# A change to a kernel

A Trainium2 kernel in Tile for eight cores. Each change is traced through the code before it is run; then its result is given, and at the end why.

## The inputs

From the reference program:

~~~python
D_MODEL = 2048
BATCH = 1
SEQ = 512
DEPTH = 1
CTX_LEN = 256
GRID_W = 64
D_MIX = D_MODEL
W_CONV = D_MIX // 2
W_LRU = D_MIX - W_CONV
N_CONV_GROUPS = 16
N_LRU_HEADS = 16
LRU_HEAD_DIM = W_LRU // N_LRU_HEADS
CONV_A_WIDTH = 3
CONV_A_LEFT = 1
CONV_B_WIDTH = 4
CONV_B_LEFT = 2
LRU_C = 8.0
N_DIR = 2
D_IN_PROJ = 4 * W_CONV + 2 * W_LRU
EPS = 1e-6
kernel_name = "hybrid_conv_rglru_parallel_heads_dit"
_drawn_inputs = setup_float32
def setup_float32(seed: int = 0) -> dict:
    key = jax.random.key(0)
    ks = jax.random.split(key, 20)
    f = jnp.float32
    nrm = lambda k, s, sc: jax.random.normal(k, s, f) * sc
    a0 = jax.random.uniform(ks[17], (DEPTH, N_DIR, W_LRU), f, 0.9, 0.999)
    s = a0 ** (1.0 / LRU_C)
    lru_lambda = jnp.log(s) - jnp.log1p(-s)
    return {
        "x": nrm(ks[0], (BATCH, SEQ, D_MODEL), 1.0),
        "c": nrm(ks[1], (BATCH, D_MODEL), 1.0),
        "ctx": nrm(ks[2], (BATCH, CTX_LEN, D_MODEL), 1.0),
        "c_ctx": nrm(ks[3], (D_MODEL,), 1.0),
        "norm_g": 1.0 + nrm(ks[4], (DEPTH, D_MODEL), 0.02),
        "w_ada": nrm(ks[5], (DEPTH, D_MODEL, 3 * D_MODEL), 0.5 * D_MODEL ** -0.5),
        "b_ada": nrm(ks[6], (DEPTH, 3 * D_MODEL), 0.02),
        "w_in": nrm(ks[7], (DEPTH, D_MODEL, D_IN_PROJ), D_MODEL ** -0.5),
        "w_conv_a": nrm(ks[8], (DEPTH, CONV_A_WIDTH, W_CONV), CONV_A_WIDTH ** -0.5),
        "w_conv_b": nrm(ks[9], (DEPTH, CONV_B_WIDTH, W_LRU), CONV_B_WIDTH ** -0.5),
        "b_conv_b": nrm(ks[10], (DEPTH, W_LRU), 0.02),
        "lru_wa": nrm(ks[11], (DEPTH, N_DIR, N_LRU_HEADS, LRU_HEAD_DIM, LRU_HEAD_DIM), LRU_HEAD_DIM ** -0.5),
        "lru_ba": nrm(ks[12], (DEPTH, N_DIR, W_LRU), 0.02),
        "lru_wx": nrm(ks[13], (DEPTH, N_DIR, N_LRU_HEADS, LRU_HEAD_DIM, LRU_HEAD_DIM), LRU_HEAD_DIM ** -0.5),
        "lru_bx": nrm(ks[14], (DEPTH, N_DIR, W_LRU), 0.02),
        "lru_lambda": lru_lambda,
        "w_out": nrm(ks[15], (DEPTH, D_MIX, D_MODEL), D_MIX ** -0.5),
        "final_g": 1.0 + nrm(ks[16], (D_MODEL,), 0.02),
    }
def setup_float32(seed=0):
    import zlib
    import numpy as np
    out = dict(_drawn_inputs(seed))
    spreads = {}
    factors = {'norm_g': 5.216,
     'lru_ba': 200.0,
     'lru_bx': 200.0,
     'final_g': 22.976,
     'ctx': 48.584,
     'c_ctx': 64.0,
     'b_conv_b': 64.0,
     'lru_lambda': 24.328,
     'w_conv_b': 7.345,
     'lru_wa': 8.0,
     'lru_wx': 8.0}
    for name, (base, spread) in spreads.items():
        noise = np.random.default_rng([zlib.crc32(name.encode()), seed]).standard_normal(out[name].shape)
        drawn = base * np.exp(spread * noise) if base else spread * noise
        out[name] = __import__('jax').numpy.asarray(drawn.astype(out[name].dtype))
    for name, factor in factors.items():
        out[name] = (out[name] * factor).astype(out[name].dtype)
    return out
def setup_inputs():
    return {k: jnp.asarray(v).astype(jnp.bfloat16) for k, v in setup_float32(0).items()}
~~~

## The kernel

This version passes the check below. Lines that stand in the diff are not repeated here, as marked.

~~~python
import concourse.bass as bass
from concourse import mybir
from concourse.libnrt import CoreAddress, get_dma_mask_from_physical, logical_to_physical_core_id
from concourse.masks import make_identity
from concourse.replica_groups import get_cc_xor_peer_info
BF = mybir.dt.bfloat16
F32 = mybir.dt.float32
ACT = mybir.ActivationFunctionType
ALU = mybir.AluOpType
ALL = ("core_a", "core_b", "hbm")
COLS = ("hbm", "core_a", "core_b")
GROUPS = [list(range(8))]
EPS = 1e-6
POOL = [mybir.EngineType.Pool]
def input_shard_spec():
    return {
        "x": (None, None, "hbm"),
        "ctx": (None, None, "hbm"),
        "norm_g": (None, COLS),
        "w_in": (None, "hbm", None),
        "w_conv_a": (None, None, ALL),
        "w_conv_b": (None, None, ALL),
        "b_conv_b": (None, ALL),
        "lru_wa": (None, None, ALL, None, None),
        "lru_wx": (None, None, ALL, None, None),
        "lru_ba": (None, None, ALL),
        "lru_bx": (None, None, ALL),
        "lru_lambda": (None, None, ALL),
        "w_out": (None, None, COLS),
        "final_g": (COLS,),
    }
def physical(arm, rank):
    return logical_to_physical_core_id(arm.logical - arm.logical % 8 + rank, arm.node_id_4)
def kernel(tc, ins, outs):
    nc = tc.nc
    out = outs[0]
    with (
        tc.sbuf_pool(name="sb", bufs=1) as sb,
        tc.psum_pool(name="ps", bufs=1) as ps,
        tc.manual_schedule(),
    ):
        V, A, G, T = nc.vector, nc.scalar, nc.gpsimd, nc.tensor
        dma = nc.sync.dma_start
        def after(inst, other):
            tc.add_manual_dep(
                inst.ins, other.ins.name, mybir.DependencyInfo(mybir.DependencyClass.Sync, mybir.DependencyReason.DATA), reason="pace the loads"
            )
            return inst
        xt = [sb.tile([128, 1024], BF, name=f"xt{i}") for i in range(6)]
        crow = sb.tile([128, 2, 16], BF, name="crow")
        def xload(i):
            src = ins["x"][0, 128 * i : 128 * i + 128, :] if i < 4 else ins["ctx"][0, 128 * i - 512 : 128 * i - 384, :]
            return dma(out=xt[i][:], in_=src)
        wssf = sb.tile([128, 16, 2, 129], F32, name="wss")
        wss = wssf[:].bitcast(BF)
        rfinf = wssf[:].rearrange("p k s c -> p (k s) c")
        rfin = rfinf.bitcast(BF)
        rss = sb.tile([128, 6], F32, name="rss")
        allS = sb.tile([128, 8, 4], F32, name="allS")
        allH = sb.tile([128, 8, 4], F32, name="allH")
        rv_ = {s: sb.tile([128, 512], BF, name=f"rv{s}") for s in range(6)}
        rvc = sb.tile([128, 256], BF, name="rvc")
# ... lines 63 to 78 stand in the diff
        pidT = T.partition_id()
        own = (pidT % 2) * 128
        oth = 128 - own
        colT = (pidT // 2) * 256
        pidV = V.partition_id()
        halfV = pidV % 2
        colV = halfV * 8 + (pidV // 2) * 2
        with tc.collective(
            replica_groups=GROUPS,
# ... lines 88 to 99 stand in the diff
                    cc.remote_dma(dst, src, remote_sem=cc.sems[sem], pid=peer.peer_pid, routing_id=peer.peer_routing_id, dma_engine_mask=peer.peer_dma_mask)
                cc.wait_inc(cc.sems[sem], 16, acquire=[dst])
            def allgather(dst, src, sem):
                inc = cc.remote_dma_broadcast_einops(dst, src, remote_sem=cc.sems[sem], repeat="R p f -> S p R f")
# ... lines 104 to 113 stand in the diff
            vc = sb.tile([128, 259], BF, name="vc")
            G.memset(vl[:], 0.0)
            G.memset(vc[:], 0.0)
            onesp = sb.tile([128, 67], F32, name="onesp")
            G.memset(onesp[:], 0.0)
            G.memset(onesp[:, 2:66], 1.0)
# ... lines 120 to 191 stand in the diff
            half = lambda t: t[:].rearrange("p (j h) f -> p j h f", h=2)[:, :, bass.ds(halfV, 1), :].rearrange("p j h f -> p j (h f)")
            V.tensor_copy(sown[:], half(allS))
            sq3 = sumsq(3)
            pair_send(rss[:, 0:4], ss[:, 0:4], 0)
            scl = lambda t, k, v: t[:, k // 2, (k % 2) * 2 + v : (k % 2) * 2 + v + 1]
            hT = sb.tile([128, 8, 512], BF, name="hT")
            hT2 = sb.tile([128, 8, 512], BF, name="hT2")
            hTc = sb.tile([128, 8, 256], BF, name="hTc")
            for k in range(8):
                if k % 4 < 2:
# ... lines 202 to 210 stand in the diff
                p = bank(f"p{s}")
                pmm(p, s, off, hT2 if x is None else x, 0, 512, last, **kw)
                return p
# ... lines 214 to 352 stand in the diff
            qs = sb.tile([128, 512], BF, name="qs")
            av = [sb.tile([128, 768], F32, name=f"av{d}") for d in range(2)]
            tau = [sb.tile([128, 768], F32, name=f"tau{d}") for d in range(2)]
            st = [sb.tile([128, 768], BF, name=f"st{d}") for d in range(2)]
            bv = [sb.tile([128, 768], BF, name=f"bv{d}") for d in range(2)]
            ix = [sb.tile([128, 768], BF, name=f"ix{d}") for d in range(2)]
            hv = [sb.tile([128, 768], BF, name=f"hv{d}") for d in range(2)]
            def gates(lat, d):
                lo_x, n = (256, 512) if lat else (0, 256)
                for w in range(2):
                    pg = bank("pg", "A")
# ... lines 364 to 442 stand in the diff
            bg = sb.tile([128, 512], BF, name="bg")
            for t in range(2):
                puo = bank("puo")
                pmm(puo, 2, own, hT2, 256 * t, 256, last=False)
                fold(puo, rv_[2][:, hs(t)], 256)
                pbo = bank("pbo")
                pmm(pbo, 0, own, hT2, 256 * t, 256, last=False)
                fold(pbo, rv_[0][:, hs(t)], 256)
                ct = cu[:, 4 * t : 4 * t + 4, :]
                V.tensor_tensor(ct[:, :, 1:65], r4(puo[:, 0:256]), r4(cs[:, hs(t)]), op=ALU.mult)
                pz = bank("pz")
                for j in range(3):
                    T.matmul(r4(pz[:, 0:256]), dga[:, j, :], ct[:, :, j : j + 64], start=(j == 0), stop=(j == 2))
                V.tensor_mul(bg[:, hs(t)], pbo[:, 0:256], gs[:, hs(t)])
                V.tensor_mul(ya[t][:], pz[:, 0:256], bg[:, hs(t)])
                allgather(yall[0][:, :, hs(t)], ya[t][:], 13 + t)
            osbf = sb.tile([128, 4, 129], F32, name="osb")
            osb = osbf[:].bitcast(BF)
            sqo = sb.tile([128, 256], BF, name="sqo")
            po = [ps.tile([128, 256], F32, name=f"po{i}", tag="A", bufs=4) for i in range(4)]
            def out_b(i):
                T.matmul(po[i][:], ident[:], xt[i][:, bass.ds(colT, 256)], start=True, stop=False)
                for r in range(8):
                    T.matmul(po[i][:], yall[1][:, r, 128 * i : 128 * i + 128], wout[:, 8 + r, :], start=False, stop=False)
            def out_a(i):
                for r in range(8):
                    T.matmul(po[i][:], yall[0][:, r, 128 * i : 128 * i + 128], wout[:, r, :], start=False, stop=(r == 7))
            tot = sb.tile([128, 4], F32, name="tot")
            fin = [sb.tile([128, 8, 256], BF, name=f"fin{i}", tag=f"win{(4, 5, 3, 1)[i]}") for i in range(4)]
            def ship(i):
                A.activation(sqo[:], po[i][:], ACT.Square, accum_out=osbf[:, i, 128:129])
                V.tensor_mul(osb[:, i, 0:256], po[i][:], fgb[:])
                for arm in tc.SwitchCoreId(POOL, n=128):
                    me = arm.logical % 8
                    dst = physical(arm, 0)
                    addr = CoreAddress.from_physical(dst)
                    slot = (me % 2) * 4 + me // 2
                    cc.remote_dma(
                        rfinf[:, 8 * i + slot, :],
                        osbf[:, i, :],
                        remote_sem=cc.sems[15 + i],
                        pid=addr.pnc,
                        routing_id=addr.rid,
                        dma_engine_mask=get_dma_mask_from_physical(physical(arm, me), dst),
                    )
                    if me == 0:
                        total = sum(bin(get_dma_mask_from_physical(physical(arm, r), dst)).count("1") for r in range(8))
                        cc.wait_inc(cc.sems[15 + i], total, acquire=[rfinf[:, 8 * i : 8 * i + 8, :]])
            def finish(i, between=None):
                V.tensor_reduce(
                    tot[:, i : i + 1], rfinf[:, 8 * i : 8 * i + 8, 128:129].rearrange("p a b -> p (a b)"), axis=mybir.AxisListType.X, op=ALU.add
                )
                A.activation(tot[:, i : i + 1], tot[:, i : i + 1], ACT.Sqrt, scale=1.0 / 2048, bias=eps[:])
                if between is not None:
                    ship(between)
                V.reciprocal(tot[:, i : i + 1], tot[:, i : i + 1])
                for e in range(2):
                    V.tensor_scalar_mul(fin[i][:, 4 * e : 4 * e + 4, :], rfin[:, 8 * i + 4 * e : 8 * i + 4 * e + 4, 0:256], tot[:, i : i + 1])
                    dma(out=out[0, 128 * i : 128 * i + 128, 1024 * e : 1024 * e + 1024], in_=fin[i][:, 4 * e : 4 * e + 4, :].rearrange("p a b -> p (a b)"))
            out_b(0)
            out_b(1)
            out_a(0)
            ship(0)
            out_a(1)
            ship(1)
            out_b(2)
            out_a(2)
            finish(0, 2)
            out_b(3)
            out_a(3)
            finish(1, 3)
            finish(2)
            finish(3)
~~~

## The check

Each version is built for the chip and then run in the instruction-level simulator with its race detector on. The run must end, and the outputs must be finite and agree with the reference within bounds. A version can fail by a data race, a semaphore race, a deadlock, NaN or inf, wrong values, a read of memory that it has not written, or a refusal by the build. The simulator fills memory that was never written with NaN and refuses most reads of bytes that still belong to an earlier tile. Tile gives a tile its slot at its first write; tiles of one tag take their slots in the order in which the code first writes them, while other ready work may be reordered; a deadlock over slots is found when the kernel is built. The race detector takes semaphore waits and drains, with what follows from them, as order. Queue order serves between TensorE's matmuls and transposes, except in the row-tile case below; on another engine it does not order a compute instruction's write after an earlier compute instruction's read, whatever the distance. It also counts as data races, when nothing orders them, two engines on one PSUM bank and 32-partition quadrant, reads included; two matmuls from different row tiles of one tiling mode into one bank and quadrant; and two Pool instructions in which different Q7 cores both read or both write the same 16 partitions, the cores being counted from each operand's start partition. A wait on an engine's compute instruction covers its earlier compute instructions. Most reads of SBUF or PSUM bytes last written under another tensor's name are refused, padding included.

## Change 1, to the kernel above

~~~diff
--- before.py
+++ after.py
@@ -63,16 +63,21 @@
         rbias = sb.tile([128, 2], F32, name="rbias")
         yall = [sb.tile([128, 8, 512], BF, name="yall0"), sb.tile([128, 8, 512], BF, name="yall1")]
         G.memset(wssf[:, :, :, 128:129], 0.0)
+        prow = sb.tile([52, 128], BF, name="prow")
         xload(0)
         dma(out=crow[:, 0, :], in_=ins["c"][0, :].rearrange("(p k) -> p k", k=16))
-        xload(1)
+        dma(out=prow[2:50, :], in_=ins["b_ada"][0, :].rearrange("(j p) -> j p", p=128))
+        dma(out=prow[50:52, :], in_=ins["lru_lambda"][0])
+        dma(out=prow[0:2, :], in_=ins["norm_g"][0, :].rearrange("(j p) -> j p", p=128))
         dma(out=crow[:, 1, :], in_=ins["c_ctx"][:].rearrange("(p k) -> p k", k=16))
         adav = ins["w_ada"][0, :, :].rearrange("(p k) c -> p k c", k=16)
-        def adaload(eng, col, s, h):
-            return eng.dma_start(out=wss[:, 8 * h : 8 * h + 8, s, 0:256], in_=adav[:, 8 * h : 8 * h + 8, bass.ds(col + 2048 * s, 256)])
+        wgt = sb.tile([128, 16, 256], BF, name="wsc", tag="wgt")
         pidA = A.partition_id()
         colA = (pidA % 2) * 1024 + (pidA // 2) * 256
-        prow = sb.tile([50, 128], BF, name="prow")
+        for h in range(2):
+            A.dma_start(out=wgt[:, 8 * h : 8 * h + 8, :], in_=adav[:, 8 * h : 8 * h + 8, bass.ds(colA + 2048, 256)])
+        for i in range(1, 4):
+            xload(i)
         pid = nc.sync.partition_id()
         jS = pid // 2
         colS = (pid % 2) * 1024 + jS * 256
@@ -88,12 +93,7 @@
             shared_outs=[t[:] for t in (rss, allS, allH, rvc, rbias, *yall, *rv_.values(), wssf)],
             sems=20,
         ) as cc:
-            adaload(A, colA, 1, 0)
-            adaload(A, colA, 1, 1)
-            xload(2)
-            xload(3)
-            A.dma_start(out=prow[0:2, :], in_=ins["norm_g"][0, :].rearrange("(j p) -> j p", p=128))
-            A.dma_start(out=prow[2:50, :], in_=ins["b_ada"][0, :].rearrange("(j p) -> j p", p=128))
+            xload(4)
             def pair_send(dst, src, sem):
                 for arm in tc.SwitchCoreId(POOL, n=128):
                     peer = get_cc_xor_peer_info(arm.logical, 1, node_id_4=arm.node_id_4)
@@ -104,10 +104,12 @@
                 cc.wait_inc(cc.sems[sem], inc, acquire=[dst])
             ident = sb.tile([128, 128], BF, name="ident")
             make_identity(nc, ident[:])
+            ones = sb.tile([128, 128], BF, name="ones")
+            G.memset(ones[:], 1.0)
             eps = sb.tile([128, 1], F32, name="eps")
             G.memset(eps[:], EPS)
-            ones = sb.tile([128, 128], BF, name="ones")
-            G.memset(ones[:], 1.0)
+            mhalf = sb.tile([128, 6], F32, name="mhalf")
+            G.memset(mhalf[:], -0.5)
             wbd = sb.tile([128, 2, 2, 128], BF, name="wbd")
             G.memset(wbd[:], 0.0)
             vl = sb.tile([128, 8, 67], F32, name="vl")
@@ -120,72 +122,77 @@
             cu = sb.tile([128, 8, 66], BF, name="cu")
             G.memset(cu[:], 0.0)
             junk = sb.tile([128, 1], F32, name="junk")
-            mhalf = sb.tile([128, 6], F32, name="mhalf")
-            G.memset(mhalf[:], -0.5)
             sqa = sb.tile([128, 1024], BF, name="sqa")
             sqv = sb.tile([128, 1024], BF, name="sqv")
             ss = sb.tile([128, 6], F32, name="ss")
             rs = sb.tile([128, 6], F32, name="rs")
-            xh = [sb.tile([128, 1024], BF, name=f"xh{i}") for i in range(2)]
             def sumsq(i):
                 if i % 2 == 0:
                     return A.activation(sqa[:], xt[i][:], ACT.Square, accum_out=ss[:, i : i + 1])
                 return V.scalar_tensor_tensor(sqv[:], xt[i][:], 1.0, xt[i][:], op0=ALU.mult, op1=ALU.mult, accum_out=ss[:, i : i + 1])
             def rstd(lo, hi):
-                G.tensor_tensor(rs[:, lo:hi], ss[:, lo:hi], rss[:, lo:hi], op=ALU.add)
-                G.tensor_scalar(rs[:, lo:hi], rs[:, lo:hi], 1.0 / 2048, EPS, op0=ALU.mult, op1=ALU.add)
+                V.tensor_add(rs[:, lo:hi], ss[:, lo:hi], rss[:, lo:hi])
+                V.tensor_scalar(rs[:, lo:hi], rs[:, lo:hi], 1.0 / 2048, EPS, op0=ALU.mult, op1=ALU.add)
                 G.tensor_tensor(rs[:, lo:hi], rs[:, lo:hi], mhalf[:, lo:hi], op=ALU.pow)
             def bank(name, tag="B"):
                 return ps.tile([128, 512], F32, name=name, tag=tag, bufs=4)
-            warm = bank("warm", "A")
+            warm = bank("warm")
             def spin(n):
                 for _ in range(n):
                     T.matmul(warm[:], ident[:], xt[0][:, 0:512], start=True, stop=True)
             th = sb.tile([128, 2, 16], F32, name="th")
             sc2 = sb.tile([128, 16, 2], BF, name="sc2")
             ch = sb.tile([128, 2, 16], F32, name="ch")
-            A.activation(junk[:], eps[:], ACT.Tanh)
-            sumsq(0)
-            A.activation(th[:], crow[:], ACT.Tanh, scale=0.5)
-            V.tensor_scalar(ch[:], crow[:], 0.5, None, op0=ALU.mult)
-            sumsq(1)
-            for v in range(2):
-                V.scalar_tensor_tensor(sc2[:, :, v], th[:, v, :], 1.0, ch[:, v, :], op0=ALU.add, op1=ALU.mult)
+            prm = sb.tile([128, 4], F32, name="prm")
+            bad = sb.tile([128, 3, 2], F32, name="bad")
+            b1 = sb.tile([128, 2], F32, name="b1")
+            sp = sb.tile([128, 2], F32, name="sp")
+            m4 = sb.tile([128, 2], F32, name="m4")
+            p2 = sb.tile([128, 2], F32, name="p2")
+            ppr = ps.tile([128, 52], BF, name="ppr", tag="B", bufs=4)
+            tpk = [ps.tile([128, 2, 512], BF, name=f"tpk{m}", tag="A", bufs=4) for m in range(4)]
             win = [sb.tile([128, 8, 256], BF, name=f"win{s}", tag=f"win{s}") for s in range(6)]
             wv = ins["w_in"][0, :, :].rearrange("(k p) c -> p k c", p=128)
             def winload(s, k0=0, k1=8):
                 return dma(out=win[s][:, k0:k1, :], in_=wv[:, k0:k1, bass.ds(jS * 256 + 1024 * s, 256)])
-            tpk = [ps.tile([128, 2, 512], BF, name=f"tpk{m}", tag="A", bufs=4) for m in range(4)]
+            ms = sb.tile([128, 2, 2], F32, name="ms")
+            msh = sb.tile([128, 2, 2], F32, name="msh")
+            def ada(w, pa):
+                for j in range(2):
+                    for k in range(16):
+                        last = T.matmul(pa[:, j, :], w[:, k, 128 * j : 128 * j + 128], sc2[:, k, :], start=(k == 0), stop=(k == 15))
+                return last
+            spin(2)
+            T.transpose(ppr[:], prow[:], ident[0:52, 0:52])
+            spin(9)
+            A.activation(junk[:], eps[:], ACT.Softplus)
+            V.tensor_scalar(ch[:], crow[:], 0.5, None, op0=ALU.mult)
+            V.tensor_copy(prm[:, 0:2], ppr[:, 0:2])
+            V.tensor_copy(prm[:, 2:4], ppr[:, 50:52])
+            V.tensor_copy(bad[:], ppr[:, 2:50].rearrange("p (s q) -> p s q", s=3)[:, :, bass.ds(colV, 2)])
+            V.tensor_scalar_add(b1[:], bad[:, 1, :], 1.0)
+            A.activation(sp[:], prm[:, 2:4], ACT.Softplus, scale=-1.0)
+            A.activation(th[:], crow[:], ACT.Tanh, scale=0.5)
+            V.tensor_scalar_mul(m4[:], sp[:], -4.0)
+            V.tensor_scalar_mul(p2[:], sp[:], 2.0)
+            for v in range(2):
+                V.scalar_tensor_tensor(sc2[:, :, v], th[:, v, :], 1.0, ch[:, v, :], op0=ALU.add, op1=ALU.mult)
+            sumsq(0)
+            pa = ps.tile([128, 2, 2], F32, name="pas", tag="B", bufs=4)
+            lastpa = ada(wgt, pa)
+            spin(3)
             def xtrans(i):
                 for k in range(8):
                     T.transpose(tpk[k // 2][:, k % 2, 128 * i : 128 * i + 128], xt[i][:, 128 * k : 128 * k + 128], ident[:])
-            ms = sb.tile([128, 2, 2], F32, name="ms")
-            msh = sb.tile([128, 2, 2], F32, name="msh")
-            def ada(s, pa):
-                for j in range(2):
-                    for k in range(16):
-                        last = T.matmul(pa[j][:], wss[:, k, s, 128 * j : 128 * j + 128], sc2[:, k, :], start=(k == 0), stop=(k == 15))
-                return last
-            ppr = ps.tile([128, 50], BF, name="ppr", tag="B", bufs=4)
-            pa = [ps.tile([128, 2], F32, name=f"pas{j}", tag="B", bufs=4) for j in range(2)]
-            spin(14)
-            xtrans(0)
-            xtrans(1)
-            T.transpose(ppr[:], prow[:], ident[0:50, 0:50])
-            lastpa = ada(1, pa)
-            prm = sb.tile([128, 2], F32, name="prm")
-            bad = sb.tile([128, 3, 2], F32, name="bad")
-            b1 = sb.tile([128, 2], F32, name="b1")
-            V.tensor_copy(prm[:], ppr[:, 0:2])
-            V.tensor_copy(bad[:], ppr[:, 2:50].rearrange("p (s q) -> p s q", s=3)[:, :, bass.ds(colV, 2)])
-            V.tensor_scalar_add(b1[:], bad[:, 1, :], 1.0)
             for j in range(2):
-                V.tensor_scalar(ms[:, j, :], pa[j][:], b1[:, j : j + 1], prm[:, j : j + 1], op0=ALU.add, op1=ALU.mult)
+                V.tensor_scalar(ms[:, j, :], pa[:, j, :], b1[:, j : j + 1], prm[:, j : j + 1], op0=ALU.add, op1=ALU.mult)
             allgather(allS[:], ms[:].rearrange("p a b -> p (a b)"), 10)
             after(winload(4, 0, 4), lastpa)
             winload(4, 4, 8)
-            xtrans(2)
-            xtrans(3)
+            xload(5)
+            for i in range(4):
+                xtrans(i)
+            sumsq(1)
             sumsq(2)
             sown = sb.tile([128, 4, 4], F32, name="sown")
             shown = sb.tile([128, 4, 4], F32, name="shown")
@@ -202,9 +209,9 @@
                     V.tensor_scalar_mul(hT[:, k, :], tpk[k // 2][:, k % 2, :], scl(sown, k, 0))
                 else:
                     A.activation(hT[:, k, :], tpk[k // 2][:, k % 2, :], ACT.Identity, scale=scl(sown, k, 0))
-            def pmm(p, s, off, x, lo, n, last=True, ks=(0, 1, 2, 3, 4, 5, 6, 7)):
+            def pmm(p, s, off, x, lo, n, last=True, ks=(0, 1, 2, 3, 4, 5, 6, 7), first=True):
                 for k in ks:
-                    T.matmul(p[:, 0:n], win[s][:, k, bass.ds(off, 128)], x[:, k, lo : lo + n], start=(k == ks[0]), stop=(k == ks[-1] and last))
+                    T.matmul(p[:, 0:n], win[s][:, k, bass.ds(off, 128)], x[:, k, lo : lo + n], start=(first and k == ks[0]), stop=(k == ks[-1] and last))
             def fold(p, src, n=512):
                 T.matmul(p[:, 0:n], ident[:], src, start=False, stop=True)
             def proj(s, off, x=None, last=True, **kw):
@@ -214,139 +221,149 @@
             sn = {s: sb.tile([128, 512], BF, name=f"sn{s}") for s in range(6)}
             snc = sb.tile([128, 256], BF, name="snc")
             r8 = lambda ap: ap.rearrange("p (a b) -> p a b", a=8)
-            after(winload(5), sq3)
-            xload(4)
-            xload(5)
-            prow2 = sb.tile([14, 128], BF, name="prow2")
+            after(dma(out=wss[:, 0:8, 0, 0:256], in_=adav[:, 0:8, bass.ds(colS, 256)]), sq3)
+            dma(out=wss[:, 8:16, 0, 0:256], in_=adav[:, 8:16, bass.ds(colS, 256)])
+            prow2 = sb.tile([12, 128], BF, name="prow2")
             dma(out=prow2[0:2, :], in_=ins["lru_ba"][0])
             dma(out=prow2[2:4, :], in_=ins["lru_bx"][0])
-            dma(out=prow2[4:6, :], in_=ins["lru_lambda"][0])
-            dma(out=prow2[6:9, :], in_=ins["w_conv_a"][0])
-            dma(out=prow2[9:13, :], in_=ins["w_conv_b"][0])
-            dma(out=prow2[13:14, :], in_=ins["b_conv_b"][:, :])
-            early = (2, 3, 0, 1, 6, 7, 4, 5)
-            pvp = proj(4, oth, hT, ks=early)
-            ev4 = A.activation(sn[4][:], pvp[:], ACT.Identity)
-            rstd(0, 4)
-            dR = sb.tile([128, 4, 128], BF, name="dR")
-            for i in range(4):
-                G.tensor_scalar(dR[:, i, :], ident[:], rs[:, i : i + 1], None, op0=ALU.mult)
-            pair_send(rv_[4][:], sn[4][:], 2)
-            after(adaload(nc.sync, colS, 0, 0), ev4)
-            adaload(nc.sync, colS, 0, 1)
+            dma(out=prow2[4:7, :], in_=ins["w_conv_a"][0])
+            dma(out=prow2[7:11, :], in_=ins["w_conv_b"][0])
+            dma(out=prow2[11:12, :], in_=ins["b_conv_b"][:, :])
+            winload(5)
             for h in range(2):
                 for w, nm in enumerate(("lru_wa", "lru_wx")):
                     dma(out=wbd[64 * h : 64 * h + 64, :, w, 64 * h : 64 * h + 64], in_=ins[nm][0, :, h].rearrange("d i j -> i d j"))
-            winload(3)
-            pvo = proj(4, own, hT, last=False)
-            pR = bank("pR", "A")
-            T.matmul(pR[:], ones[:], dR[:].rearrange("p a b -> p (a b)"), start=True, stop=True)
-            Rb = sb.tile([128, 512], BF, name="Rb")
-            A.activation(Rb[:], pR[:], ACT.Identity)
+            spin(4)
+            pvp = proj(4, oth, hT, ks=(2, 3, 0, 1, 6, 7, 4, 5))
+            rstd(0, 4)
             sumsq(4)
-            for k in range(4):
-                V.tensor_mul(hT2[:, k, :], hT[:, k, :], Rb[:])
-            for k in range(4, 8):
-                G.tensor_mul(hT2[:, k, :], hT[:, k, :], Rb[:])
-            pqp = proj(5, oth, hT)
-            fold(pvo, rv_[4][:])
-            ppr2 = ps.tile([128, 14], BF, name="ppr2", tag="A", bufs=4)
-            T.transpose(ppr2[:], prow2[:], ident[0:14, 0:14])
-            prq = sb.tile([128, 14], F32, name="prq")
-            V.tensor_copy(prq[:], ppr2[:])
-            sp = sb.tile([128, 2], F32, name="sp")
-            A.activation(sp[:], prq[:, 4:6], ACT.Softplus, scale=-1.0)
-            A.activation(junk[:], sp[:, 0:1], ACT.Tanh)
             sumsq(5)
+            ev4 = A.activation(sn[4][:], pvp[:], ACT.Identity)
+            pair_send(rv_[4][:], sn[4][:], 2)
             pair_send(rss[:, 4:6], ss[:, 4:6], 1)
-            A.activation(sn[5][:], pqp[:], ACT.Identity)
-            pair_send(rv_[5][:], sn[5][:], 3)
-            pqo = proj(5, own, hT)
-            pah = [ps.tile([128, 2], F32, name=f"pah{j}", tag="A", bufs=4) for j in range(2)]
-            ada(0, pah)
-            hb = sb.tile([128, 4], F32, name="hb")
-            wb = lambda j: prq[:, 9 + j : 10 + j]
-            acl = sb.tile([128, 8, 64], F32, name="acl")
-            def tap(j):
-                V.scalar_tensor_tensor(acl[:], vl[:, :, j : j + 64], wb(j), acl[:], op0=ALU.mult, op1=ALU.add)
-            V.tensor_tensor(vl[:, :, 2:66], r8(pvo[:]), r8(Rb[:]), op=ALU.mult)
-            V.tensor_scalar_mul(hb[:], prq[:, 0:4], 0.5)
-            V.tensor_scalar(acl[:], vl[:, :, 0:64], wb(0), prq[:, 13:14], op0=ALU.mult, op1=ALU.add)
-            for j in range(2):
-                lastmod = V.tensor_scalar(msh[:, j, :], pah[j][:], bad[:, 0, j : j + 1], None, op0=ALU.add)
-            allgather(allH[:], msh[:].rearrange("p a b -> p (a b)"), 11)
-            after(winload(1), lastmod)
-            rstd(4, 6)
-            tap(1)
-            for i in range(2):
-                V.tensor_scalar_mul(xh[i][:], xt[4 + i][:], rs[:, 4 + i : 5 + i])
-            V.tensor_copy(shown[:], half(allH))
-            shb = sb.tile([128, 8], BF, name="shb")
-            V.tensor_copy(shb[:].rearrange("p (a b) -> p a b", a=4), shown[:, :, 0::2])
-            pbias = ps.tile([128, 2, 2], F32, name="pbias", tag="A", bufs=4)
-            for m in range(2):
-                for g, s in ((0, 4), (1, 5)):
-                    for k in range(8):
-                        T.matmul(pbias[:, m, g : g + 1], win[s][:, k, 128 * m : 128 * m + 128], shb[:, k : k + 1], start=(k == 0), stop=(k == 7))
-            bsb = sb.tile([128, 2, 2], F32, name="bsb")
-            def shift(k):
-                if k in (4, 5):
-                    A.activation(hT2[:, k, :], hT2[:, k, :], ACT.Identity, bias=scl(shown, k, 0))
-                else:
-                    (G if k == 7 else V).tensor_scalar(hT2[:, k, :], hT2[:, k, :], scl(shown, k, 0), None, op0=ALU.add)
-            for k in (4, 5, 0, 1):
-                shift(k)
-            V.tensor_copy(bsb[:, 1, :], pbias[:, bass.ds(1 - halfV, 1), :].rearrange("p a b -> p (a b)"))
-            bcp = V.tensor_copy(bsb[:, 0, :], pbias[:, bass.ds(halfV, 1), :].rearrange("p a b -> p (a b)"))
-            pair_send(rbias[:], bsb[:, 1, :], 4)
-            for k in (7, 2, 3, 6):
-                shift(k)
-            wgt = sb.tile([128, 16, 256], BF, name="wgt")
-            after(dma(out=wgt[:], in_=adav[:, :, bass.ds(colS + 4096, 256)]), bcp)
+            dR = sb.tile([128, 6, 128], BF, name="dR")
+            for i in range(4):
+                V.tensor_scalar_mul(dR[:, i, :], ident[:], rs[:, i : i + 1])
             tpc = [ps.tile([128, 4, 256], BF, name=f"tpc{m}", tag="A", bufs=4) for m in range(2)]
             for i in range(2):
                 for k in range(8):
-                    T.transpose(tpc[k // 4][:, k % 4, 128 * i : 128 * i + 128], xh[i][:, 128 * k : 128 * k + 128], ident[:])
-            tap(2)
-            pgp = proj(3, oth, ks=(0, 4, 1, 2, 5, 3, 6, 7))
+                    T.transpose(tpc[k // 4][:, k % 4, 128 * i : 128 * i + 128], xt[4 + i][:, 128 * k : 128 * k + 128], ident[:])
+            pvo = bank("pvo")
+            pmm(pvo, 4, own, hT, 0, 512, last=False, ks=(0, 1, 2, 3))
+            pR = bank("pR", "A")
+            T.matmul(pR[:], ones[:], dR[:, 0:4, :].rearrange("p a b -> p (a b)"), start=True, stop=True)
+            pmm(pvo, 4, own, hT, 0, 512, last=False, ks=(4, 5, 6, 7), first=False)
             for k in range(4):
-                V.tensor_scalar(hTc[:, k, :], tpc[0][:, k, :], scl(sown, k, 1), scl(shown, k, 1), op0=ALU.mult, op1=ALU.add)
-                A.activation(hTc[:, 4 + k, :], tpc[1][:, k, :], ACT.Identity, scale=scl(sown, 4 + k, 1), bias=scl(shown, 4 + k, 1))
-            tap(3)
-            evg = A.activation(sn[3][:], pgp[:], ACT.Identity)
-            pair_send(rv_[3][:], sn[3][:], 6)
+                V.tensor_scalar_mul(hTc[:, k, :], tpc[0][:, k, :], scl(sown, k, 1))
+                A.activation(hTc[:, 4 + k, :], tpc[1][:, k, :], ACT.Identity, scale=scl(sown, 4 + k, 1))
+            Rb = sb.tile([128, 768], BF, name="Rb")
+            A.activation(Rb[:, 0:512], pR[:], ACT.Identity)
+            rstd(4, 6)
+            for k in range(3):
+                V.tensor_mul(hT2[:, k, :], hT[:, k, :], Rb[:, 0:512])
+            ppr2 = ps.tile([128, 12], BF, name="ppr2", tag="A", bufs=4)
+            T.transpose(ppr2[:], prow2[:], ident[0:12, 0:12])
+            pah = ps.tile([128, 2, 2], F32, name="pah", tag="A", bufs=4)
+            ada(wss[:, :, 0, :], pah)
+            for j in range(2):
+                lastmod = V.tensor_scalar(msh[:, j, :], pah[:, j, :], bad[:, 0, j : j + 1], None, op0=ALU.add)
+            allgather(allH[:], msh[:].rearrange("p a b -> p (a b)"), 11)
+            fold(pvo, rv_[4][:])
+            for i in (4, 5):
+                V.tensor_scalar_mul(dR[:, i, :], ident[:], rs[:, i : i + 1])
+            prq = sb.tile([128, 12], F32, name="prq")
+            V.tensor_copy(prq[:], ppr2[:])
+            pRc = bank("pRc", "A")
+            T.matmul(pRc[:, 0:256], ones[:], dR[:, 4:6, :].rearrange("p a b -> p (a b)"), start=True, stop=True)
+            A.activation(Rb[:, 512:768], pRc[:, 0:256], ACT.Identity)
             pcx = bank("pcx", "A")
             pmm(pcx, 4, oth, hTc, 0, 256)
             A.activation(snc[:], pcx[:, 0:256], ACT.Identity)
             pair_send(rvc[:], snc[:], 5)
+            for k in (6, 7):
+                G.tensor_mul(hT2[:, k, :], hT[:, k, :], Rb[:, 0:512])
             pcv = bank("pcv", "A")
             pmm(pcv, 4, own, hTc, 0, 256)
+            hb = sb.tile([128, 4], F32, name="hb")
+            wah = sb.tile([128, 3], F32, name="wah")
+            wb = lambda j: prq[:, 7 + j : 8 + j]
+            bcv = prq[:, 11:12]
+            acl = sb.tile([128, 8, 64], F32, name="acl")
+            def tap(j):
+                V.scalar_tensor_tensor(acl[:], vl[:, :, j : j + 64], wb(j), acl[:], op0=ALU.mult, op1=ALU.add)
+            for k in (3, 4, 5):
+                V.tensor_mul(hT2[:, k, :], hT[:, k, :], Rb[:, 0:512])
+            V.tensor_tensor(vl[:, :, 2:66], r8(pvo[:]), r8(Rb[:, 0:512]), op=ALU.mult)
+            V.tensor_copy(shown[:], half(allH))
+            shb = sb.tile([128, 8, 2], BF, name="shb")
+            V.tensor_copy(shb[:].rearrange("p a v -> p (a v)"), shown[:].rearrange("p a b -> p (a b)"))
+            def shift(k):
+                if k >= 4:
+                    A.activation(hT2[:, k, :], hT2[:, k, :], ACT.Identity, bias=scl(shown, k, 0))
+                else:
+                    V.tensor_scalar(hT2[:, k, :], hT2[:, k, :], scl(shown, k, 0), None, op0=ALU.add)
+            pbias = ps.tile([128, 2, 2], F32, name="pbias", tag="A", bufs=4)
+            for m in range(2):
+                for k in range(8):
+                    T.matmul(pbias[:, m, :], win[4][:, k, 128 * m : 128 * m + 128], shb[:, k, :], start=(k == 0), stop=(k == 7))
+            bsb = sb.tile([128, 2, 2], F32, name="bsb")
+            for k in (0, 4, 1, 5, 2, 6, 3, 7):
+                shift(k)
+                if k == 1:
+                    V.tensor_copy(bsb[:, 1, :], pbias[:, bass.ds(1 - halfV, 1), :].rearrange("p a b -> p (a b)"))
+                    bcp = V.tensor_copy(bsb[:, 0, :], pbias[:, bass.ds(halfV, 1), :].rearrange("p a b -> p (a b)"))
+            pair_send(rbias[:], bsb[:, 1, :], 4)
+            after(winload(3), bcp)
+            winload(1)
+            wgt = sb.tile([128, 16, 256], BF, name="wgt", tag="wgt")
+            dma(out=wgt[:], in_=adav[:, :, bass.ds(colS + 4096, 256)])
+            winload(2)
+            wout = sb.tile([128, 16, 256], BF, name="wout")
+            wov = ins["w_out"][0, :, :].rearrange("(q p) c -> p q c", p=128)
+            dma(out=wout[:, 8:16, :], in_=wov[:, 8:16, :])
+            winload(0)
+            dma(out=wout[:, 0:8, :], in_=wov[:, 0:8, :])
+            fgb = sb.tile([128, 256], BF, name="fgb")
+            dma(out=fgb[:], in_=ins["final_g"][:].partition_broadcast(128))
             wt = sb.tile([128, 64], F32, name="wt")
             wtj = sb.tile([128, 64], F32, name="wtj")
+            wtc = sb.tile([128, 256], F32, name="wtc")
             dgb = sb.tile([128, 4, 128], BF, name="dgb")
             dga = sb.tile([128, 3, 128], BF, name="dga")
-            wah = sb.tile([128, 3], F32, name="wah")
             G.tensor_scalar(wt[:], onesp[:, 0:64], wb(0), None, op0=ALU.mult)
             for j in range(1, 4):
                 G.tensor_scalar(wtj[:], onesp[:, j : j + 64], wb(j), None, op0=ALU.mult)
                 G.tensor_add(wt[:], wt[:], wtj[:])
             for j in range(4):
-                G.tensor_scalar(dgb[:, j, :], ident[:], wb(j), None, op0=ALU.mult)
-            G.tensor_scalar(wah[:], prq[:, 6:9], 0.5, None, op0=ALU.mult)
-            for j in range(3):
-                G.tensor_scalar(dga[:, j, :], ident[:], wah[:, j : j + 1], None, op0=ALU.mult)
-            m4 = sb.tile([128, 2], F32, name="m4")
-            p2 = sb.tile([128, 2], F32, name="p2")
-            V.tensor_scalar_mul(m4[:], sp[:], -4.0)
-            V.tensor_scalar_mul(p2[:], sp[:], 2.0)
+                A.activation(dgb[:, j, :], ident[:], ACT.Identity, scale=wb(j))
+            G.tensor_scalar(wah[:], prq[:, 4:7], 0.5, None, op0=ALU.mult)
+            pqp = proj(5, oth, ks=(0, 4, 1, 5, 2, 6, 3, 7))
+            A.activation(sn[5][:], pqp[:], ACT.Identity)
+            pair_send(rv_[5][:], sn[5][:], 3)
+            vcf = sb.tile([128, 256], F32, name="vcf")
+            V.tensor_add(vcf[:], pcv[:, 0:256], rvc[:])
+            V.tensor_mul(vc[:, 2:258], vcf[:], Rb[:, 512:768])
+            pcc = bank("pcc", "A")
+            for j in range(4):
+                T.matmul(pcc[:, 0:256], dgb[:, j, :], vc[:, j : j + 256], start=(j == 0), stop=(j == 3))
+            V.tensor_scalar_mul(hb[:], prq[:, 0:4], 0.5)
+            V.tensor_scalar(acl[:], vl[:, :, 0:64], wb(0), bcv, op0=ALU.mult, op1=ALU.add)
+            tap(1)
             btot = sb.tile([128, 2], F32, name="btot")
-            hbq = sb.tile([128, 1], F32, name="hbq")
             xb = sb.tile([128, 1024], BF, name="xb")
             V.tensor_add(btot[:], bsb[:, 0, :], rbias[:])
+            V.tensor_copy(wtc[:], wt[:, 32:33].broadcast_to([128, 256]))
+            V.tensor_copy(wtc[:, 0:32], wt[:, 0:32])
+            V.tensor_copy(wtc[:, 224:256], wt[:, 32:64])
+            V.tensor_scalar(wtc[:], wtc[:], btot[:, 1:2], bcv, op0=ALU.mult, op1=ALU.add)
+            V.tensor_add(xb[:, 0:256], wtc[:], pcc[:, 0:256])
+            A.activation(xb[:, 768:1024], xb[:, 0:256], ACT.Identity)
+            tap(2)
+            tap(3)
             V.scalar_tensor_tensor(
                 r8(xb[:, 256:768]), wt[:].unsqueeze(1).broadcast_to([128, 8, 64]), btot[:, 0:1], acl[:], op0=ALU.mult, op1=ALU.add
             )
-            V.tensor_scalar_mul(hbq[:], btot[:, 1:2], 0.5)
+            pqo = proj(5, own)
             tg = [[sb.tile([128, 768], F32, name=f"tg{d}{w}") for w in range(2)] for d in range(2)]
             qn = sb.tile([128, 512], F32, name="qn")
             tq = sb.tile([128, 512], F32, name="tq")
@@ -364,79 +381,77 @@
                     T.matmul(pg[:, 0:n], wbd[:, d, w, :], xb[:, lo_x : lo_x + n], start=True, stop=True)
                     lo = (256 if d == 0 else 0) if lat else (0 if d == 0 else 512)
                     A.activation(tg[d][w][:, lo : lo + n], pg[:, 0:n], ACT.Tanh, scale=0.5, bias=hb[:, 2 * w + d : 2 * w + d + 1])
-            V.tensor_add(vc[:, 2:258], pcv[:, 0:256], rvc[:])
-            after(winload(2), evg)
+            def decay(d):
+                A.activation(av[d][:], tg[d][0][:], ACT.Exp, scale=m4[:, d : d + 1], bias=m4[:, d : d + 1])
+                A.activation(tau[d][:], tg[d][0][:], ACT.Tanh, scale=p2[:, d : d + 1], bias=p2[:, d : d + 1])
+                V.scalar_tensor_tensor(ix[d][:], tg[d][1][:], 1.0, xb[:, 256 * d : 256 * d + 768], op0=ALU.add, op1=ALU.mult)
+            gates(False, 0)
             gates(True, 0)
+            V.tensor_add(qn[:], pqo[:], rv_[5][:])
+            pgp = bank("pgp")
+            pmm(pgp, 3, oth, hT2, 0, 512, last=False, ks=(0, 1, 2, 3))
+            decay(0)
+            gates(False, 1)
             gates(True, 1)
+            pmm(pgp, 3, oth, hT2, 0, 512, ks=(4, 5, 6, 7), first=False)
+            V.tensor_copy(sn[3][:], pgp[:])
+            pair_send(rv_[3][:], sn[3][:], 6)
+            decay(1)
+            A.activation(tq[:], qn[:], ACT.Tanh, scale=0.5)
             pgo = proj(3, own)
-            pcc = bank("pcc", "A")
-            for j in range(4):
-                T.matmul(pcc[:, 0:256], dgb[:, j, :], vc[:, j : j + 256], start=(j == 0), stop=(j == 3))
-            V.tensor_scalar(xb[:, 0:256], pcc[:, 0:256], prq[:, 13:14], None, op0=ALU.add)
-            V.tensor_copy(xb[:, 768:1024], xb[:, 0:256])
-            V.tensor_add(qn[:], pqo[:], rv_[5][:])
-            V.tensor_mul(qn[:], qn[:], Rb[:])
+            pcp = proj(1, oth)
+            V.scalar_tensor_tensor(qs[:], tq[:], 1.0, qn[:], op0=ALU.add, op1=ALU.mult)
             pgc = ps.tile([128, 2], F32, name="pgc", tag="A", bufs=4)
             for j in range(2):
                 for k in range(16):
                     T.matmul(pgc[:, j : j + 1], wgt[:, k, 128 * j : 128 * j + 128], sc2[:, k, 0:1], start=(k == 0), stop=(k == 15))
-            gates(False, 0)
-            gates(False, 1)
-            wout = sb.tile([128, 16, 256], BF, name="wout")
-            wov = ins["w_out"][0, :, :].rearrange("(q p) c -> p q c", p=128)
-            dma(out=wout[:, 8:16, :], in_=wov[:, 8:16, :])
-            pcp = proj(1, oth)
             gcol = sb.tile([128, 2], F32, name="gcol")
             dg = sb.tile([128, 2, 128], BF, name="dg")
             gtb = sb.tile([128, 256], BF, name="gtb")
             gf = sb.tile([128, 512], F32, name="gf")
             tgg = sb.tile([128, 512], F32, name="tgg")
             gs = sb.tile([128, 512], F32, name="gs")
+            V.tensor_add(gf[:], pgo[:], rv_[3][:])
+            A.activation(tgg[:], gf[:], ACT.Tanh, scale=0.5)
+            V.tensor_copy(sn[1][:], pcp[:])
+            pair_send(rv_[1][:], sn[1][:], 7)
             V.tensor_add(gcol[:], pgc[:], bad[:, 2, :])
             for j in range(2):
                 V.tensor_scalar_mul(dg[:, j, :], ident[:], gcol[:, j : j + 1])
-            V.tensor_add(gf[:], pgo[:], rv_[3][:])
-            A.activation(tq[:], qn[:], ACT.Tanh, scale=0.5, bias=hbq[:])
             for d in range(2):
-                V.scalar_tensor_tensor(ix[d][:], tg[d][1][:], 1.0, xb[:, 256 * d : 256 * d + 768], op0=ALU.add, op1=ALU.mult)
+                A.activation(st[d][:], tau[d][:], ACT.Sqrt, scale=0.0625)
+            pco_ = bank("pco_")
+            pmm(pco_, 1, own, hT2, 0, 512, ks=(0, 1, 2, 3), last=False)
             pgr = ps.tile([128, 256], F32, name="pgr", tag="A", bufs=4)
             T.matmul(pgr[:], ones[:], dg[:].rearrange("p a b -> p (a b)"), start=True, stop=True)
-            A.activation(sn[1][:], pcp[:], ACT.Identity)
-            pair_send(rv_[1][:], sn[1][:], 7)
-            for d in range(2):
-                A.activation(av[d][:], tg[d][0][:], ACT.Exp, scale=m4[:, d : d + 1], bias=m4[:, d : d + 1])
-                A.activation(tau[d][:], tg[d][0][:], ACT.Tanh, scale=p2[:, d : d + 1], bias=p2[:, d : d + 1])
+            pmm(pco_, 1, own, hT2, 0, 512, ks=(4, 5, 6, 7), first=False)
             A.activation(gtb[:], pgr[:], ACT.Identity)
-            A.activation(tgg[:], gf[:], ACT.Tanh, scale=0.5)
-            G.tensor_scalar(tq[:], tq[:], 1.0, None, op0=ALU.add)
-            pco_ = proj(1, own)
-            winload(0)
-            dma(out=wout[:, 0:8, :], in_=wov[:, 0:8, :])
-            fgb = sb.tile([128, 256], BF, name="fgb")
-            dma(out=fgb[:], in_=ins["final_g"][:].partition_broadcast(128))
+            for j in range(3):
+                G.tensor_scalar(dga[:, j, :], ident[:], wah[:, j : j + 1], None, op0=ALU.mult)
             cs = sb.tile([128, 512], BF, name="cs")
-            V.scalar_tensor_tensor(qs[:], qn[:], btot[:, 1:2], tq[:], op0=ALU.add, op1=ALU.mult)
-            V.tensor_add(cs[:], pco_[:], rv_[1][:])
-            V.scalar_tensor_tensor(gs[:], tgg[:], 1.0, gf[:], op0=ALU.add, op1=ALU.mult)
-            pup = proj(2, oth)
-            A.activation(sn[2][:], pup[:], ACT.Identity)
-            pair_send(rv_[2][:], sn[2][:], 8)
-            for d in range(2):
-                A.activation(st[d][:], tau[d][:], ACT.Sqrt, scale=0.0625)
-            for d in range(2):
+            def scan(d):
                 V.tensor_mul(ix[d][:], ix[d][:], st[d][:])
                 V.scalar_tensor_tensor(bv[d][:], av[d][:], 1.0, ix[d][:], op0=ALU.add, op1=ALU.mult)
                 o = slice(None) if d == 0 else slice(None, None, -1)
                 V.tensor_tensor_scan(hv[d][:, o], av[d][:, o], bv[d][:, o], 0.0, op0=ALU.mult, op1=ALU.add)
+            scan(0)
+            pup = proj(2, oth)
+            A.activation(sn[2][:], pup[:], ACT.Identity)
+            pair_send(rv_[2][:], sn[2][:], 8)
+            scan(1)
+            yb = sb.tile([128, 512], BF, name="yb")
+            V.tensor_add(yb[:], hv[0][:, 256:768], hv[1][:, 0:512])
+            V.tensor_mul(yb[:], yb[:], qs[:])
             pbp = proj(0, oth)
             A.activation(sn[0][:], pbp[:], ACT.Identity)
             pair_send(rv_[0][:], sn[0][:], 9)
-            yb = sb.tile([128, 512], BF, name="yb")
-            V.tensor_add(yb[:], hv[0][:, 256:768], hv[1][:, 0:512])
-            V.tensor_mul(yb[:], yb[:], qs[:])
+            for q in range(8, 16):
+                G.tensor_mul(wout[:, q, :], wout[:, q, :], gtb[:])
             allgather(yall[1][:], yb[:], 12)
-            for q in (*range(8, 16), *range(8)):
+            for q in range(8):
                 G.tensor_mul(wout[:, q, :], wout[:, q, :], gtb[:])
+            V.scalar_tensor_tensor(gs[:], tgg[:], 1.0, gf[:], op0=ALU.add, op1=ALU.mult)
+            V.tensor_add(cs[:], pco_[:], rv_[1][:])
             hs = lambda t: slice(256 * t, 256 * t + 256)
             r4 = lambda ap: ap.rearrange("p (a b) -> p a b", a=4)
             ya = [sb.tile([128, 256], BF, name=f"ya{t}") for t in range(2)]
~~~

### Trace

1. The diff, hunk by hunk.
 - Setup: `prow` grows to 52 rows and its loads move to the sync queue. Scale weights go to a new tile `wsc` (tag `wgt`) instead of `wss[:, :, 1, :]`. `adaload` disappears.
 - Collective entry: the two `adaload(A, colA, 1, h)` calls are removed and `xload(4)` is added.
 - Constants: `ones` and `mhalf` memsets move.
 - Prologue: lambda joins `prow`. The modulation matmuls read `wgt` into one `pas` bank. `rstd` moves two operations to VectorE.
 - `pmm` gains `first`.
 - Middle: the context path is normalised after projection through `Rb[:, 512:768]`, `pah` becomes one tile, `shb` becomes [128, 8, 2], `pbias` uses only `win[4]`, and q is projected from shifted `hT2`. `wgt` is loaded a second time under the same tag.
 - Gates, scan and tail: reordered, with split `pgp` and `pco_` groups.

2. `prow`. Rows 0:2, 2:50 and 50:52 come from three DMAs, 2 + 48 + 2 = 52. `lru_lambda[0]` per core is [2, 128], since 1024 / 8 = 128. The transpose gives `ppr` [128, 52] in bf16. The count is even, so the paired 2-byte transpose writes land cleanly. `prm[:, 2:4]` takes columns 50:52 and `bad` takes 2:50 as 3 by 16. The remaining `prow2` rows are 2, 2, 3, 4, 1 = 12; `wb(j)` reads 7 + j, `bcv` reads 11, `wah` reads 4:7. The indices agree.

3. Tag `wgt`. First tile: two halves of eight k-blocks, written fully, read by `ada(wgt, pa)` in 32 matmuls. Second tile: first written by `dma(out=wgt[:], ...)`, whole, long after those matmuls. The slot is free by then and every byte read by `pgc` is rewritten under the new name. This closes.

4. Accumulation groups. `pa[:, j, :]` for j = 0 finishes at k = 15 before j = 1 starts. The Trainium skill's PSUM page says a start clears bits and not data over the bank, so a finished group survives. `pbias[:, m, :]` is the same. `pvo`: ks (0,1,2,3) start at k = 0, then `first=False` for 4..7, then `fold` with stop; `pR` between them is another bank. `pgp` and `pco_` likewise start once and do not clear themselves.

5. PSUM slots, tag A. `tpk0..3` fill four slots; `hT` evacuation frees them for `tpc0`, `tpc1`, `pR`, `ppr2`. `pah` needs a fifth: the `hTc` evacuations read `tpc` and wait on `sown`, the transposes and what stands ahead of them in their queues, none of which needs `pah`, so a slot comes free. `pRc`, `pcx` and `pcv` follow after `Rb`, `prq` and `msh` readers that sit earlier in their queues. `pbias` is read at `k == 1` in the shift loop; its matmuls need only `shb` and `win[4]`. `pcc` and the `pg` tiles then cycle.

6. Tag B. `warm`, `ppr`, `pas`, `pvp` take four slots; `pvo` can replace `warm` after `spin(4)`. Later `pqp`, `pqo`, `pgp`, `pgo`, `pcp`, `pco_`, `pup`, `pbp` each find a tile whose reader does not depend on them: for `pbp` that is `pgo`, read by `gf`. No cycle appears.

7. Sync queue and Pool. `winload(4, 0, 4)` waits for `lastpa`, which needs `wsc` from the ScalarE queue and `crow`, loaded earlier. `xload(5)` behind it is needed only by `sumsq(5)` and the later transposes. The wait on `sq3` needs `xt[3]`, loaded near the front.

8. Arithmetic. `shown` flattens to index (k // 2) * 4 + (k % 2) * 2 + v = 2k + v, so `shb[:, k, v]` is right. `pbias[:, m, v]` gives `btot[:, 0]` for latent and `btot[:, 1]` for context. For context, (pcv + rvc) * Rb is the unshifted normalised value, and the shift returns as `wtc * btot[:, 1:2] + bcv`. `wt[0]`, `wt[1]` and `wt[63]` are the edge columns; `wtc` places `wt[0:32]` first, `wt[32:64]` last and `wt[32]` between, matching a 256-long zero-padded window. `qn` now carries its shift from `hT2`, so dropping `hbq` is consistent.

9. The removed `adaload(A, colA, 1, h)` wrote `wss[:, 8h:8h+8, 1, 0:256]`. Who else reads those bytes? `rfinf = wssf[:].rearrange("p k s c -> p (k s) c")` makes row 2k + s, 32 rows in all, and `rfin` is its bf16 view. `finish(i)` reads `rfin[:, 8 * i + 4 * e : 8 * i + 4 * e + 4, 0:256]`: for i = 0, e = 0, rows 0 to 3, which are (k, s) = (0,0), (0,1), (1,0), (1,1). For i = 3, e = 1, rows 28 to 31 end at (15,1). Half of all rows read have s = 1.

10. Who writes the odd rows now? On core 0, `ship(i)` fills all eight slots, since `slot = (me % 2) * 4 + me // 2` covers 0 to 7, and its `wait_inc` acquires them. But `dst = physical(arm, 0)` for every arm: cores 1 to 7 receive nothing. `finish` has no core condition, so they read their own local `wssf`. There the writers are `G.memset(wssf[:, :, :, 128:129], 0.0)`, one fp32 column per row, and the two DMAs into `wss[:, 0:8, 0, 0:256]` and `wss[:, 8:16, 0, 0:256]`, s = 0 only.

11. Could another write cover s = 1, columns 0:256? All remaining uses of `wss`, `wssf`, `rfin` and `rfinf` are printed: `shared_outs`, `ada(wss[:, :, 0, :], pah)`, the remote sends with their `wait_inc`, and `finish`. None writes it on cores 1 to 7. Before the change, the ScalarE loads left finite weights there. The untagged tile has its own slot, so the bytes hold the simulator's NaN fill.

12. Effect. On cores 1 to 7, `tot` is built from the zeroed column 128: sqrt(0 + eps), then its reciprocal, about 1000, finite. `V.tensor_scalar_mul(fin[i]..., rfin[...], tot...)` multiplies NaN from every odd row and produces NaN in `fin[i]`, which the following DMA writes into that core's `out`. The tile as a whole has been written in part, so the failure shows through the values.

13. Forecast. The waits, slots, groups and indices traced above close, and core 0's result appears right. The deletion of the s = 1 load removes the only initialiser of half the rows that seven cores multiply in `finish(0)`. This is certain on every schedule. The fault is an unwritten read by origin, and since unwritten memory is filled with NaN it should surface as NaN in `fin` and `out` on those cores. The remaining doubt is whether those cores' outputs, unused for the result, are examined.

Verdict before the run: it produces NaN or inf (chance of passing: 14 in 100).

### Result

The version read memory that it had not written, or went out of bounds.

~~~text
concourse.bass_interp.WorkerFailure: Worker process crashed during simulation: 3 (exit code 1), 4 (exit code 1), 5 (exit code 1), 7 (exit code 1), 8 (exit code 1)
Worker 3 raised RuntimeError: Attempt to read data for sbuf tensor wss_109 (id: 13) accessed memory that's partially uninitialized
(The other workers' errors are in this exception's `raised`, and on stderr.)
~~~

## Trying a fix

Step 10 found this fault: wss_109 is the tile named `wss`, and worker 3 refuses the read of its s = 1 rows in `finish`, partially uninitialized since the `adaload(A, colA, 1, h)` calls went. A repair can initialise columns 0:256 of those rows.

~~~diff
--- before.py
+++ after.py
@@ -64,4 +64,5 @@
         yall = [sb.tile([128, 8, 512], BF, name="yall0"), sb.tile([128, 8, 512], BF, name="yall1")]
         G.memset(wssf[:, :, :, 128:129], 0.0)
+        G.memset(wssf[:, :, 1, 0:128], 0.0)
         prow = sb.tile([52, 128], BF, name="prow")
         xload(0)
~~~

Fp32 columns 0:128 are bf16 columns 0:256, so the new memset with the column memset and the two s = 0 loads covers every byte `finish` reads. It runs on Pool before the collective, as the column memset does, so the sends into core 0 should be ordered after it alike. No space is added. The remaining risk is a race in the reordered code that the early stop hid. Chance of passing: 86 in 100.

The patched version passed the check.

The pass confirms that the missing bytes were columns 0:256 of the s = 1 rows, and that no second fault stood behind them for the check; the patched version was not run on a chip. The patch quiets the check and keeps all of the change, with one more Pool memset; it does not make `finish` compute anything useful on cores 1 to 7. Worker 3's message names only the tile; the rows and `finish` come from the code. Running `finish` on core 0 alone would be another place to mend.

## Why change 1 failed

The rule that decides is the refused read of unwritten bytes, given by the check's description. Before the change the two ScalarE loads of weights protected the reads in `finish`: they left finite, equally meaningless bytes in the s = 1 rows of the seven cores that receive nothing.

The first read to meet the gap is likely `V.tensor_scalar_mul` in `finish(0)` at e = 0, since the `tensor_reduce` before it reads only the zeroed column.

The patch only defines bytes. Core 0 gets all eight slots of each i.

On a chip. Only the checker objects to this; by the code and the pages no harm to the result on a chip follows (not run).

The trace in hindsight. The traced cause was right and the way it shows was not: steps 9 to 11 decided it. Step 12 is false in "so the failure shows through the values": a partly written tile did not let the read through; the simulator refused the read itself. Step 13 repeats this with "it should surface as NaN in `fin` and `out`"; the read was refused first, so step 12's "produces NaN in `fin[i]`" did not happen either. Step 13's "the only initialiser of half the rows" holds for columns 0:256, the ones that `finish` multiplies; the memset still wrote column 128 of those rows, as step 10 states. The doubt whether those cores' outputs are examined does not matter here, since the read fails before any output. The patched version passes once those columns are written, which bears out steps 9 to 11.

To carry over. When a load into a reused tile is moved elsewhere, list every later read through views of the old tile on each core, above all where only one core receives remote data but all cores run the reads. A partly written tile can fail at the read itself, before any value is examined.
